# A change to a kernel

A Trainium2 kernel in raw Bass. Each change is traced through the code before it is run; then its result is given, and at the end why.

## The inputs

From the reference program:

~~~python
D_MODEL = 1024
BATCH = 1
SEQ = 1024
DEPTH = 2
CHUNK = 64
N_MEM = 256
EPS = 1e-6
A_HEADS = 8
A_HEAD_DIM = 64
A_WIDTH = A_HEADS * A_HEAD_DIM
IDX_HEADS = 4
IDX_DIM = 64
TOPK_MAX = 256
Q_BLOCK = 128
S5_WIDTH = D_MODEL - A_WIDTH
S5_GROUP = 16
S5_GROUPS = S5_WIDTH // S5_GROUP
S5_STATE = 64
CONV_WIDTH = 3
X_HEADS = 4
X_HEAD_DIM = 128
X_WIDTH = X_HEADS * X_HEAD_DIM
D_FF = 2816
N_EVEN = (DEPTH + 1) // 2
N_ODD = DEPTH // 2
EVEN_SPLIT_SIZES = (A_WIDTH, A_HEAD_DIM, A_HEAD_DIM, IDX_HEADS * IDX_DIM, IDX_DIM, IDX_HEADS, S5_WIDTH)
EVEN_IN = A_WIDTH + 2 * A_HEAD_DIM + IDX_HEADS * IDX_DIM + IDX_DIM + IDX_HEADS + S5_WIDTH
kernel_name = "hybrid_dsa_s5_shortconv_trunk"
~~~

The reference program's inputs, by name, type and shape:

~~~text
x: float32 [1, 1024, 1024]
mem: float32 [1, 256, 1024]
norm_mix: float32 [2, 1024]
norm_x: float32 [2, 1024]
norm_mem: float32 [2, 1024]
norm_ffn: float32 [2, 1024]
even_w_in: float32 [1, 1024, 1476]
even_w_out: float32 [1, 1024, 1024]
a_q_norm: float32 [1, 64]
a_k_norm: float32 [1, 64]
s5_lam_re: float32 [1, 32, 64]
s5_lam_im: float32 [1, 32, 64]
s5_log_step: float32 [1, 32]
s5_b_re: float32 [1, 32, 64, 16]
s5_b_im: float32 [1, 32, 64, 16]
s5_c_re: float32 [1, 32, 16, 64]
s5_c_im: float32 [1, 32, 16, 64]
s5_d: float32 [1, 512]
s5_w_glu: float32 [1, 512, 512]
s5_b_glu: float32 [1, 512]
odd_w_in: float32 [1, 1024, 3072]
odd_conv_w: float32 [1, 3, 1024]
odd_conv_b: float32 [1, 1024]
odd_w_out: float32 [1, 1024, 1024]
x_w_q: float32 [2, 1024, 512]
x_w_kv: float32 [2, 1024, 1024]
x_w_o: float32 [2, 512, 1024]
x_q_norm: float32 [2, 128]
x_k_norm: float32 [2, 128]
f_w_up: float32 [2, 1024, 5632]
f_conv_w: float32 [2, 3, 2816]
f_conv_b: float32 [2, 2816]
f_w_down: float32 [2, 2816, 1024]
~~~

## The kernel

This version passes the check below. Parts that the changes do not touch are left out, as marked.

~~~python
from contextlib import ExitStack
import concourse.bass as bass
from concourse import mybir
F32 = mybir.dt.float32
R32 = mybir.dt.float32r
ACT = mybir.ActivationFunctionType
ALU = mybir.AluOpType
AXX = mybir.AxisListType.X
P = 128
D = 1024
T = 1024
KT = D // P
HALF = 512
# ... lines 14 to 16 left out
AH, AD = 8, 64
IH = 4
S5L = 8
NCH = T // S5L
NG, GC, NS = 32, 16, 64
NPR = NG // 2
# ... lines 23 to 25 left out
FT = FF // P
GRP = 2
NGRP = FT // GRP
OGRP = KT // GRP
EPS = 1e-6
NEG = -1.0e30
VW = AD + IH
TWO_PI = 6.283185307179586
PI_A = 6.28125
PI_B = 0.0019350051879882812
PI_C = TWO_PI - PI_A - PI_B
RAW, WSL = 2, 4
# ... lines 38 to 43 left out
PANEL0, TILE0 = {}, {}
# ... lines 45 to 50 left out
PCOLS = {}
# ... lines 52 to 58 left out
    PCOLS[_n] = _c
    _c += _w
NSMALL = PCOLS["lre"]
NPAR = _c
GROUPED_NORM = {"mlp0": "ffn0", "odd": "mix1", "mlp1": "ffn1"}
NORMS = ["mix0", "x0", "ffn0", "mix1", "x1", "ffn1", "end"]
def norm_base(name, tag):
    before = NORMS[:NORMS.index(tag)]
    if name in ("nb", "diag", "R"):
        return sum(t not in ("x0", "x1") for t in before)
    if name == "x":
        return KT * sum(t != "mix0" for t in before)
# ... lines 71 to 77 stand in the diff
def build(nc, A):
    ctx = ExitStack()
    with ctx:
        sems = {}
        def S(name):
            if name not in sems:
                sems[name] = ctx.enter_context(nc.semaphore(name))
            return sems[name]
# ... lines 86 to 90 left out
        def at(name, shape, dt, offset):
            return nc.alloc_sbuf_tensor_at(name, shape, dt, offset=offset)
        K = 1024
        oX, oGX, oRAW, oWS, oHID = region(32 * K), region(64 * K), region(RAW * 4 * K), region(WSL * 8 * K), region(32 * K)
        oKV, oR, oSQ = region(8 * K), region(4 * K), region(4 * K)
        oT0 = region(4 * (T + 8))
        oT = [oT0] + [region(4 * K) for _ in range(4)]
# ... lines 98 to 101 left out
        X = at("X", [P, KT, T], F32, oX)
        GH = at("GH", [P, KT, T], R32, oGX)
        GL = at("GL", [P, KT, T], R32, oGX + 32 * K)
        RAWS = at("RAWS", [P, RAW, 8, P], F32, oRAW)
# ... lines 106 to 109 left out
        R = at("R", [P, T], F32, oR)
# ... lines 111 to 114 left out
        ident = at("ident", [P, P], F32, oCON)
# ... lines 116 to 125 left out
        cnt = at("cnt", [P, 8], F32, oSM + 64 + 576)
# ... lines 127 to 130 left out
        KK = at("KK", [P, T], F32, oHID + 16 * K)
        IQ = at("IQ", [P, 2, T], F32, oHID + 20 * K)
        IK = at("IK", [P, T], F32, oHID + 28 * K)
# ... lines 134 to 139 stand in the diff
            SC[b] = at(f"SC{b}", [P, (b + 1) * P], F32, o)
            o += 4 * (b + 1) * P
        RL = at("RL", [P, 2, T], F32, o)
        BI = [at(f"BI{i}", [P, T], F32, o + i * 4 * K) for i in range(2)]
# ... lines 144 to 148 left out
        MS = [at(f"MS{i}", [P, T], F32, oT[1 + i]) for i in range(2)]
        PP = [at(f"PP{i}", [P, T], F32, oT[3 + i]) for i in range(2)]
# ... lines 151 to 157 stand in the diff
        WTR = at("WTR", [P, NPR, P], F32, oGX + 32 * K)
        WTI = at("WTI", [P, NPR, P], F32, oGX + 40 * K)
        HR = at("HR", [P, NPR, NCH], F32, oGX + 32 * K)
        HI = at("HI", [P, NPR, NCH], F32, oGX + 40 * K)
        YT = at("YT", [P, 4, S5L, NCH], F32, oGX + 32 * K)
        KS = at("KS", [GC, NG, P], F32, oGX + 48 * K)
        GR = at("GR", [P, NPR, NCH], F32, oGX + 48 * K)
        GI = at("GI", [P, NPR, NCH], F32, oGX + 56 * K)
        YS = at("YS", [P, NG, NCH], F32, oGX + 48 * K)
# ... lines 167 to 174 stand in the diff
        YB = at("YB", [P, 4, T], F32, oT[1])
        ZT = [at(f"ZT{i}", [P, T], F32, oKV + i * 4 * K) for i in range(2)]
        BBR = at("BBR", [P, NPR, GC], F32, oT[0])
        BBI = at("BBI", [P, NPR, GC], F32, oT[0] + 1024)
        BT = at("BT", [P, NPR, GC], F32, oT[0] + 2048)
# ... lines 180 to 192 left out
        PS = nc.alloc_psum_tensor("PS", [P, 8, HALF], F32)
# ... lines 194 to 196 left out
        def bank2(b):
            return PS[:, b:b + 2, :].rearrange("p a b -> p (a b)")
        def par(name, i=0, w=1):
            c = PCOLS[name]
            return PAR[:, c + i:c + i + w]
        UD = nc.dram_tensor("u_bounce", [NG, GC, S5L, NCH], F32, kind="Internal").ap()
        YD = nc.dram_tensor("y_bounce", [NG, GC, S5L, NCH], F32, kind="Internal").ap()
        mm = nc.tensor.matmul
        block = ctx.enter_context(nc.Block())
        @block.sync
# ... lines 207 to 216 stand in the diff
                    sp.wait_ge(S("raw_free"), i * RAW + (s - (RAW - 1)))
                    sp.dma_start(RAWS[:, s, :, :],
                                 rounds[bass.ds(i, 1), s].rearrange("o p k m -> p (o k) m")
                                 ).then_inc(S(f"raw_full{s}"), 16)
        @block.gpsimd
        def _(pool):
            g = nc.gpsimd
            g.memset(ident[:], 0.0).then_inc(S("con"), 1)
            g.memset(ones[:], 1.0).then_inc(S("ones"), 1)
            g.memset(bones[:], 0.0).then_inc(S("con"), 1)
            g.memset(epsc[:, 0:1], EPS).then_inc(S("con"), 1)
            g.memset(epsc[:, 1:2], TWO_PI / 4).then_inc(S("con"), 1)
            g.memset(T0[:], 0.0).then_inc(S("con"), 1)
            pool.wait_ge(S("con"), 5)
            g.affine_select(out=ident[:], in_=ident[:], compare_op=ALU.not_equal, fill=1.0, base=0,
                            pattern=[[-1, P]], channel_multiplier=1).then_inc(S("con"), 1)
# ... lines 233 to 243 stand in the diff
                pool.wait_ge(S("ws_hi"), n + 1)
                g.tensor_tensor(WL[:, s, :, :], RAWS[:, r, :, :], WH[:, s, :, :].bitcast(F32),
                                ALU.subtract).then_inc(S("ws_full"), 1)
                pool.wait_ge(S("ws_full"), n + 1)
                pool.sem_inc(S("raw_free"), 1)
            def split_alone(n):
                pool.wait_ge(S(f"raw_full{n % RAW}"), 16 * (n // RAW + 1))
# ... lines 251 to 284 stand in the diff
            last = NPANEL - (NPANEL - nin) % WSL
            with pool.Fori(nin, last, WSL) as i:
                for s in range(WSL):
                    pool.wait_ge(S(f"raw_full{s % RAW}"), i * (16 // RAW) + 16 * (s // RAW + 1))
                    pool.wait_ge(S("ws_free"), i + (s - WSL + 1))
                    pool.sem_inc(S("split_begun"), 1)
# ... lines 291 to 294 left out
        def _(pe):
            def open_panel(n, it=0):
                pe.wait_ge(S("ws_full"), it + (n + 1))
            def open_acc(t, it=0):
                if not (isinstance(it, int) and t + it < 2):
                    pe.wait_ge(S("acc_free"), it + (t - 1))
            owed = []
            def signal(ins):
                if owed:
                    ins.then_inc(S(owed.pop(0)), 1)
            def settle(t):
                pe.wait_ge(S("acc_full"), t)
                while owed:
                    pe.sem_inc(S(owed.pop(0)), 1)
            def gemm(n, t, hi, lo, kt=KT, k0=0, ready=None, it=0):
# ... lines 310 to 322 left out
                ins.then_inc(S("acc_full"), 1)
            def done_panel():
                owed.append("ws_free")
            def norm_a(tag):
                pe.wait_ge(S("sq"), norm_base("sq", tag) + 1)
                for b in range(NBLK):
                    ins = mm(PS[:, 4, b:b + 1], SQ[:, b * P:(b + 1) * P], ones[:, 0:1], start=True, stop=True)
                ins.then_inc(S("na"), 1)
            def norm_b(tag):
                pe.wait_ge(S("diag"), norm_base("diag", tag) + 1)
# ... lines 333 to 348 stand in the diff
                    n = (b + 1) * P
                    for h in range(IH):
# ... lines 351 to 361 left out
            def memory_sum(l):
                pe.wait_ge(S("me_sq"), l + 1)
                mm(PS[:, 7, 0:M], ones[:], MR[:, 0, :], start=True, stop=True).then_inc(S("me_ss"), 1)
# ... lines 365 to 418 left out
            pe.wait_ge(S("con"), 8)
            pe.wait_ge(S("ones"), 1)
            n0, t0 = PANEL0["in"], TILE0["in"]
            for m in range(12):
                open_panel(n0 + m)
                gemm(n0 + m, t0 + m, GH, GL,
                     ready=(lambda k: pe.wait_ge(S("gx"), k + 1)) if m == 0 else None)
                done_panel()
                if m == 0:
# ... lines 428 to 436 stand in the diff
                    pe.wait_ge(S("q_sq"), j + 1)
                    if j == 0:
# ... lines 439 to 449 left out
            pe.wait_ge(S("w_ready"), 1)
            for i, src in enumerate((WR, WI)):
                for q in range(4):
# ... lines 453 to 456 left out
                        pe.wait_ge(S("q_rms"), 1)
                    for j in range(4):
# ... lines 459 to 465 stand in the diff
                    pe.wait_ge(S("wt_evac"), 5 + q) if rnd == 0 else pe.wait_ge(S("ks_evac"), q + 1)
                    for j in range(4):
# ... lines 468 to 474 left out
            pe.wait_ge(S("us_in"), 8 * 16)
# ... lines 476 to 560 left out
            def grouped(tag, nup, ngrp):
                n0, t0 = PANEL0[tag], TILE0[tag]
                per = nup + 2
                tper = nup + 8
                dn = S("hid")
                def up(n, t, first=False, it=0, tit=0):
                    for j in range(nup):
                        open_panel(n + j, it)
                        gemm(n + j, t + j, GH, GL, it=tit,
                             ready=(lambda k: pe.wait_ge(S("gx"), norm_base("gx", GROUPED_NORM[tag]) + k + 1)) if first and j == 0 else None)
# ... lines 571 to 575 left out
                def down(n, t, buf, hid, it=0, tit=0, hit=0):
# ... lines 577 to 584 left out
                    owed.append("used")
                up(n0, t0, first=True)
# ... lines 587 to 593 stand in the diff
                        up(n1, t1, it=it, tit=tit)
# ... lines 595 to 603 stand in the diff
                    g = 0
                while g < ngrp - 1:
                    up(n1, t1)
                    down(n1 + nup, t1 + nup, g % 2, GRP * (g + 1))
                    n1, t1 = n1 + per, t1 + tper
# ... lines 609 to 676 left out
        def _(act):
            a = nc.scalar
            def gx(tag, k, n=None):
# ... lines 680 to 682 left out
                a.activation(GH[:, k, :], X[:, k, :], ACT.Copy, scale=par(tag, k)).then_inc(S("gh"), 1)
                if k == 0:
                    a.activation(SQ[:], X[:, k, :], ACT.Square).then_inc(S("sqt"), 1)
                else:
                    if k >= 3:
                        act.wait_ge(S("sqa"), norm_base("sqa", tag) + k - 2)
                    a.activation(TT[2 + k % 2][:], X[:, k, :], ACT.Square).then_inc(S("sqt"), 1)
            def norm(tag, both=True):
                act.wait_ge(S("na"), norm_base("na", tag) + 1)
                act.wait_ge(S("con"), 8)
                a.activation(rTa[:], PS[:, 4, 0:NBLK], ACT.Sqrt, bias=epsc[:, 0:1], scale=1.0 / D).then_inc(S("rta"), 1)
                if both:
                    act.wait_ge(S("nb"), norm_base("nb", tag) + 1)
# ... lines 696 to 702 stand in the diff
                    ib = (b - TOPK // P) * IH + h
                    act.wait_ge(S("ix_full"), ib + 1)
                    if ib >= 2:
                        act.wait_ge(S("sc"), ib - 1)
                    a.activation(RL[:, h % 2, 0:n], bank2(4 + 2 * (h % 2))[:, 0:n], ACT.Relu).then_inc(S("rl"), 1)
# ... lines 708 to 718 left out
            a.activation(TT[3][:], bank2(5), ACT.Sqrt, bias=epsc[:, 0:1], scale=1.0 / AD).then_inc(S("k_rms"), 1)
            act.wait_ge(S("q_var"), 1)
            a.activation(fqa[:], fq[:], ACT.Sqrt, bias=epsc[:, 0:1], scale=1.0 / AD).then_inc(S("q_rms"), 1)
# ... lines 722 to 742 stand in the diff
                    a.activation(dst[:, 4 * q:4 * q + 4, :].rearrange("p a b -> p (a b)"), PS[:, 4 + q, :],
                                 ACT.Copy).then_inc(S("wt_evac"), 1)
            for i in range(8):
# ... lines 746 to 749 left out
                dst = KS[:, 2 * pr:2 * pr + 8, :].rearrange("p (a e) b -> p e a b", e=2)[:, e]
                a.activation(dst, PS[0:GC, 4 + q, :].rearrange("p (a b) -> p a b", a=4), ACT.Copy).then_inc(S("ks_evac"), 1)
# ... lines 752 to 758 stand in the diff
                act.wait_ge(S("ys_full"), i + 1)
                pr = rnd * 8 + half * 4
                dst = YS[:, 2 * pr:2 * pr + 8, :].rearrange("p (a e) b -> p e a b", e=2)[:, e]
                a.activation(dst, PS[:, 4 + q, :].rearrange("p (a b) -> p a b", a=4), ACT.Copy).then_inc(S("ys_evac"), 1)
            act.wait_ge(S("ys_evac"), 8)
            for s in range(S5L):
                act.dma_start(YD[:, :, s, :].rearrange("g c j -> c g j"), YS[s * GC:(s + 1) * GC, :, :]).then_inc(S("y_out"), 16)
# ... lines 766 to 768 left out
            for m in range(4):
# ... lines 770 to 772 left out
                a.activation(GH[:, m, :], YB[:, m, :], ACT.Copy).then_inc(S("yb_hi"), 1)
# ... lines 774 to 778 left out
            def exps(i):
# ... lines 780 to 783 left out
                a.activation(PP[i % 2][:, 0:n], MS[i % 2][:, 0:n], ACT.Exp, bias=sm1[:, 2 + i % 2:3 + i % 2],
                             scale=fq[:, i:i + 1], accum_out=sm1[:, 4 + i % 2:5 + i % 2]).then_inc(S("p_exp"), 1)
# ... lines 786 to 856 left out
            def grouped(tag, l, ngrp, nxt):
                hid = S("hh")
                norm(GROUPED_NORM[tag])
                def tile(f, cnt, j, it=0):
                    c = it + cnt
                    if tag == "odd":
                        w2, bias = par("ocw", 16 + f), par("ocb", f)
                    else:
                        c0, c1 = PCOLS[f"fcw{l}"] + 2 * FT, PCOLS[f"fcb{l}"]
                        if isinstance(f, int):
                            w2, bias = PAR[:, c0 + f:c0 + f + 1], PAR[:, c1 + f:c1 + f + 1]
                        else:
                            w2, bias = PAR[:, bass.ds(f + c0, 1)], PAR[:, bass.ds(f + c1, 1)]
                    act.wait_ge(S("sig"), grouped_base("sig", tag) + c + 1)
                    a.activation(TT[1][:], T0[:, 2:T + 2], ACT.Identity, bias=bias, scale=w2).then_inc(S("tap"), 1)
                    if tag != "odd":
                        act.wait_ge(S("conv"), grouped_base("conv", tag) + c + 1)
                        a.activation(TT[1][:], TT[1][:], ACT.Silu).then_inc(S("act"), 1)
                    act.wait_ge(S("h"), grouped_base("h", tag) + c + 1)
                    a.activation(HH[:, j, :], TT[2][:], ACT.Copy).then_inc(hid, 1)
# ... lines 877 to 879 left out
                if pairs > 1:
                    with act.Fori(0, pairs) as i:
                        it = i * (2 * GRP)
# ... lines 883 to 921 left out
        def _(dve):
            v = nc.vector
            chain = [0]
            def link(ins):
                chain[0] += 1
                ins.then_inc(S("dve_chain"), 1)
                dve.wait_ge(S("dve_chain"), chain[0])
# ... lines 929 to 939 left out
            def norm(tag, both=True):
                dve.wait_ge(S("rta"), norm_base("rta", tag) + 1)
                v.reciprocal(rT[:], rTa[:]).then_inc(S("rt"), 1)
# ... lines 943 to 948 left out
            def sq_done(tag):
                dve.wait_ge(S("sqa"), norm_base("sqa", tag) + KT - 1)
                dve.sem_inc(S("sq"), 1)
# ... lines 952 to 955 left out
            dve.wait_ge(S("con"), 8)
            norm("mix0")
# ... lines 958 to 967 stand in the diff
            def take_query(m):
                p = evac(t0 + 3 + m)
                v.tensor_copy(Q[:, m, :], p).then_inc(S("q_copy"), 1)
# ... lines 971 to 977 stand in the diff
                                ALU.mult).then_inc(S("vv"), 1)
            dve.wait_ge(S("vv"), NBLK)
            dve.wait_ge(S("acc_free"), t0 + 4)
            dve.sem_inc(S("v_evac"), 1)
            B0 = TOPK // P
            for b in range(B0, NBLK):
                n = (b + 1) * P
                for h in range(IH):
# ... lines 986 to 990 left out
                    else:
                        dve.wait_ge(S("sc"), ib)
                        v.scalar_tensor_tensor(SC[b][:], RL[:, h % 2, 0:n], iw, SC[b][:], ALU.mult,
                                               ALU.add).then_inc(S("sc"), 1)
# ... lines 995 to 999 left out
            def search(r):
                for b in range(B0, NBLK):
                    ins = v.tensor_scalar(JK[b][:], SC[b][:], col(cand, b).bitcast(F32), 0.0, ALU.is_ge,
                                          ALU.add, accum_out=col(cnt, b))
                link(ins)
                if r == 0:
                    link(v.tensor_scalar(thr[:, 0:NB], cnt[:, 0:NB], TOPK - 0.5, -1.0, ALU.is_lt, ALU.mult))
                    link(v.tensor_scalar(cand[:, 0:NB], thr[:, 0:NB], 1 << 30, None, ALU.bitwise_xor))
                    return
                link(v.tensor_scalar(bit[:, 0:NB], cnt[:, 0:NB], TOPK - 0.5, float(1 << (31 - r)), ALU.is_ge, ALU.mult))
                if r < 31:
                    v.scalar_tensor_tensor(cand[:, 0:NB], thr[:, 0:NB], 1 << (30 - r), bit[:, 0:NB], ALU.bitwise_xor,
                                           ALU.bitwise_xor)
                link(v.tensor_tensor(thr[:, 0:NB], thr[:, 0:NB], bit[:, 0:NB], ALU.bitwise_xor))
            step = 0
# ... lines 1015 to 1022 left out
            dve.sem_inc(S("acc_free"), 1)
# ... lines 1024 to 1029 left out
            for m in range(4):
                p = evac(t0 + 8 + m)
                if m == 1:
                    dve.wait_ge(S("k_rms"), 1)
                    v.reciprocal(TT[2][:], TT[3][:]).then_inc(S("k_r"), 1)
# ... lines 1035 to 1039 left out
                v.tensor_tensor(UP[m % 2][:].rearrange("p s j -> p j s"), p.rearrange("p (j s) -> p j s", s=S5L),
                                R[:].rearrange("p (j s) -> p j s", s=S5L), ALU.mult).then_inc(S("u_evac"), 1)
                dve.wait_ge(S("u_evac"), m + 1)
                dve.sem_inc(S("acc_free"), 1)
                for _ in range(2):
                    search(step)
                    step += 1
# ... lines 1047 to 1111 stand in the diff
            for _ in range(3):
                cmul(nxt_[0], nxt_[1], cur[0], cur[1], cur[0], cur[1], sv(15))
                cur, nxt_ = nxt_, cur
            w = 1
            while w < NCH:
                sh = [P, NPR, w]
                b3 = lambda x: x.rearrange("p (n o) -> p n o", o=1).broadcast_to(sh)
# ... lines 1119 to 1132 left out
            dve.sem_inc(S("ks_d"), 1)
            dve.wait_ge(S("bu_full"), 2)
            dve.wait_ge(S("mm_in"), 8 * 16)
# ... lines 1136 to 1142 left out
            mul(f2(GI), xi, f2(TBR))
            sub(f2(GI), f2(GI), f2(TM))
            for gg in (GR, GI):
# ... lines 1146 to 1151 stand in the diff
            dve.sem_inc(S("ring_back"), 1)
            t0 = TILE0["glu"]
            for m in range(4):
# ... lines 1155 to 1160 left out
                dve.sem_inc(S("acc_free"), 1)
# ... lines 1162 to 1164 left out
                v.tensor_tensor(GL[:, 4 + m, :], z[:], GH[:, 4 + m, :].bitcast(F32), ALU.subtract).then_inc(S("yb"), 1)
# ... lines 1166 to 1228 left out
                    dve.sem_inc(S("acc_free"), 1)
# ... lines 1230 to 1255 left out
                dve.sem_inc(S("acc_free"), 1)
# ... lines 1257 to 1261 left out
                dve.sem_inc(S("acc_free"), 1)
# ... lines 1263 to 1273 left out
                dve.sem_inc(S("acc_free"), 1)
# ... lines 1275 to 1282 left out
                dve.sem_inc(S("acc_free"), 1)
# ... lines 1284 to 1329 left out
            def grouped(tag, l, nup, ngrp, nxt):
                norm(GROUPED_NORM[tag])
                dve.wait_ge(S("R"), norm_base("R", GROUPED_NORM[tag]) + 1)
# ... lines 1333 to 1336 left out
                tper = nup + 8
                def taps(f):
                    if tag == "odd":
                        return par("ocw", f), par("ocw", 8 + f)
                    c0 = PCOLS[f"fcw{l}"]
# ... lines 1342 to 1348 stand in the diff
                    if tag == "odd":
                        v.tensor_tensor(TT[3][:], p, TT[4][:], ALU.mult).then_inc(S("acc_free"), 1)
                        p = evac(t + 1, tit)
                        dve.wait_ge(S("acc_free"), tit + (t + 1))
                        v.tensor_tensor(T0[:, 2:T + 2], p, TT[3][:], ALU.mult).then_inc(S("sig"), 1)
                    else:
                        v.tensor_tensor(T0[:, 2:T + 2], p, R[:], ALU.mult).then_inc(S("sig"), 1)
                    dve.wait_ge(S("sig"), grouped_base("sig", tag) + c + 1)
                    dve.sem_inc(S("acc_free"), 1)
                    dve.wait_ge(S("tap"), grouped_base("tap", tag) + c + 1)
                    v.scalar_tensor_tensor(TT[1][:], T0[:, 1:T + 1], w1, TT[1][:], ALU.mult, ALU.add).then_inc(S("c1"), 1)
                    dve.wait_ge(S("c1"), grouped_base("c1", tag) + c + 1)
                    v.scalar_tensor_tensor(TT[1][:], T0[:, 0:T], w0, TT[1][:], ALU.mult, ALU.add).then_inc(S("conv"), 1)
                    p = evac(t + nup // GRP - 1, tit)
                    v.tensor_tensor(TT[2][:], p, R[:], ALU.mult).then_inc(S("acc_free"), 1)
                    last = "act" if tag != "odd" else "conv"
                    dve.wait_ge(S(last), grouped_base(last, tag) + c + 1)
                    dve.wait_ge(S("acc_free"), tit + (t + nup // GRP))
# ... lines 1367 to 1378 stand in the diff
                pairs = (ngrp - 1) // 2
                t1 = t0 + nup
                if pairs > 1:
                    with dve.Fori(0, pairs) as i:
                        it, tit = i * (2 * GRP), i * (2 * tper)
                        for q in range(2):
# ... lines 1385 to 1391 stand in the diff
                else:
                    g = 0
# ... lines 1394 to 1400 stand in the diff
                if nxt:
                    residual(t1, nxt, None)
# ... lines 1403 to 1413 left out
            dve.sem_inc(S("me_free"), 1)
# ... lines 1415 to 1427 left out
def kernel(**inputs):
# ... lines 1429 to 1432 left out
    I = {k: np.ascontiguousarray(a) for k, a in inputs.items()}
    panels = []
# ... lines 1435 to 1447 left out
    wv = np.concatenate([v, iw], axis=1).reshape(KT, P, VW).transpose(1, 0, 2)
# ... lines 1449 to 1481 left out
    par = np.zeros((P, NPAR), np.float32)
# ... lines 1483 to 1486 left out
        for nm, src in (("mix", "norm_mix"), ("x", "norm_x"), ("mem", "norm_mem"), ("ffn", "norm_ffn")):
# ... lines 1488 to 1520 left out
~~~

## The check

Each version is built for the chip and then run in the instruction-level simulator with its race detector on. The run must end, and the outputs must be finite and agree with the reference within bounds. A version can fail by a data race, a semaphore race, a deadlock, NaN or inf, wrong values, a read of memory that it has not written, or a refusal by the build. The simulator fills memory that was never written with NaN and refuses most reads of bytes that still belong to an earlier tile.

## Change 1, to the kernel above

~~~diff
--- before.py
+++ after.py
@@ -71,7 +71,7 @@
     return len(before) * {"gh": KT, "sqt": KT, "gx": KT, "sqa": KT - 1}.get(name, 1)
 def grouped_base(name, tag):
     if name == "used":
-        return 1 + {"mlp0": 0, "odd": NGRP, "mlp1": NGRP + OGRP}[tag]
+        return {"mlp0": 1, "odd": 1 + NGRP, "mlp1": 2 + NGRP + OGRP}[tag]
     if name == "act":
         return {"mlp0": 0, "mlp1": FT}[tag]
     return {"mlp0": 0, "odd": FT, "mlp1": FT + KT}[tag]
@@ -134,6 +134,7 @@
         WVR = at("WVR", [P, 8, VW], F32, oKV)
         WVH = at("WVH", [P, 8, VW], R32, oKV + 2176)
         WVL = at("WVL", [P, 8, VW], R32, oKV + 2 * 2176)
+        VF = at("VF", [VW, T], F32, oT[1])
         VV = at("VV", [P, NBLK, VW], F32, oR + 4608)
         SC, o = {}, oX
         for b in range(TOPK // P, NBLK):
@@ -151,7 +152,12 @@
         PT = [at(f"PT{i}", [P, T], F32, [oKV, oKV + 4 * K][i]) for i in range(2)]
         UP = [at(f"UP{i}", [P, S5L, NCH], F32, oT[1 + 3 * i]) for i in range(2)]
         US = at("US", [P, NG, NCH], F32, oGX)
-        S5P = at("S5P", [P, NPAR - NSMALL], F32, oR)
+        oS5 = oX + 25344
+        S5P = at("S5P", [P, NPAR - NSMALL], F32, oS5)
+        PW = at("PW", [P, 2, 9, NPR], F32, oS5 + 4 * (NPAR - NSMALL))
+        SV = at("SV", [P, 24, NPR], F32, oS5 + 4 * (NPAR - NSMALL) + 1152)
+        T9A = at("T9A", [P, NPR, 9, GC], F32, oWS + 18432)
+        T9B = at("T9B", [P, NPR, 9, GC], F32, oGX + 48 * K)
         WR = at("WR", [P, NPR, S5L, GC], F32, oGX + 16 * K)
         WI = at("WI", [P, NPR, S5L, GC], F32, oGX + 24 * K)
         MM = at("MM", [P, NG, P], F32, oGX + 16 * K)
@@ -167,8 +173,6 @@
         CPR = at("CPR", [P, NPR, 9, GC], F32, oWS)
         CPI = at("CPI", [P, NPR, 9, GC], F32, oWS + 9216)
         TM = at("TM", [P, NPR, NCH], F32, oWS + 18432)
-        PW = at("PW", [P, 2, 9, NPR], F32, oWS + 26624)
-        SV = at("SV", [P, 24, NPR], F32, oWS + 27776)
         TBR = at("TBR", [P, NPR, NCH], F32, oT[1])
         TBI = at("TBI", [P, NPR, NCH], F32, oT[3])
         D0 = at("D0", [P, NPR, NCH], F32, oKV)
@@ -207,10 +211,11 @@
         def _(sp):
             sp.dma_start(PAR[:], A["par"][:, 0:NSMALL]).then_inc(S("par_in"), 16)
             for k in range(KT):
+                if k in (0, 3):
+                    i = k // 3
+                    sp.dma_start(RAWS[:, i, :, :], A["panels"][i]).then_inc(S(f"raw_full{i}"), 16)
                 sp.dma_start(X[:, k, :], A["xT"][k * P:(k + 1) * P, :]).then_inc(S(f"x_in{k // 2}"), 16)
             sp.dma_start(WVR[:], A["wv"]).then_inc(S("wv_in"), 16)
-            for i in range(RAW):
-                sp.dma_start(RAWS[:, i, :, :], A["panels"][i]).then_inc(S(f"raw_full{i}"), 16)
             rounds = A["panels"].rearrange("(n r) p k m -> n r p k m", r=RAW)
             with sp.Fori(1, NPANEL // RAW) as i:
                 for s in range(RAW):
@@ -233,11 +238,6 @@
             for e in range(2):
                 pool.wait_ge(S("con"), 6 + e)
                 g.memset(bones[e * 64:(e + 1) * 64, e * 64:(e + 1) * 64], 1.0).then_inc(S("con"), 1)
-            pool.wait_ge(S("con"), 8)
-            pool.wait_ge(S("wv_in"), 16)
-            g.tensor_copy(WVH[:], WVR[:]).then_inc(S("wv_hi"), 1)
-            pool.wait_ge(S("wv_hi"), 1)
-            g.tensor_tensor(WVL[:], WVR[:], WVH[:].bitcast(F32), ALU.subtract).then_inc(S("wv"), 1)
             def split(n, s):
                 r = s % RAW
                 g.tensor_copy(WH[:, s, :, :], RAWS[:, r, :, :]).then_inc(S("ws_hi"), 1)
@@ -251,34 +251,30 @@
                 if n >= WSL:
                     pool.wait_ge(S("ws_free"), n - WSL + 1)
                 split(n, n % WSL)
+            pool.wait_ge(S("con"), 8)
             nin = PANEL0["glu"]
             for n in range(nin):
                 split_alone(n)
+                if n == 1:
+                    pool.wait_ge(S("wv_in"), 16)
+                    g.tensor_copy(WVH[:], WVR[:]).then_inc(S("wv_hi"), 1)
+                    pool.wait_ge(S("wv_hi"), 1)
+                    g.tensor_tensor(WVL[:], WVR[:], WVH[:].bitcast(F32), ALU.subtract).then_inc(S("wv"), 1)
             chain = [0]
             def link(ins):
                 chain[0] += 1
                 ins.then_inc(S("pool_chain"), 1)
                 pool.wait_ge(S("pool_chain"), chain[0])
-            def cmul(orr, oi, ar, ai, br, bi, t):
-                link(g.tensor_tensor(t, ai, bi, ALU.mult))
-                link(g.tensor_tensor(orr, ar, br, ALU.mult))
-                link(g.tensor_tensor(orr, orr, t, ALU.subtract))
-                link(g.tensor_tensor(t, ai, br, ALU.mult))
-                link(g.tensor_tensor(oi, ar, bi, ALU.mult))
-                link(g.tensor_tensor(oi, oi, t, ALU.add))
             pool.wait_ge(S("b_bar"), 1)
-            bsh = [P, NPR, GC]
-            cb = lambda x: x.rearrange("p (n o) -> p n o", o=1).broadcast_to(bsh)
-            pp = lambda nm: S5P[:, PCOLS[nm] - NSMALL:PCOLS[nm] - NSMALL + NPR * GC].rearrange("p (n c) -> p n c", c=GC)
-            for s in range(S5L):
-                k = S5L - 1 - s
-                cmul(WR[:, :, s, :], WI[:, :, s, :], cb(PW[:, 0, k, :]), cb(PW[:, 1, k, :]), BBR[:], BBI[:], TM[:, :, 0:GC])
-            pool.sem_inc(S("w_ready"), 1)
-            for k in range(9):
-                cmul(CPR[:, :, k, :], CPI[:, :, k, :], cb(PW[:, 0, k, :]), cb(PW[:, 1, k, :]), pp("cre"), pp("cim"),
-                     TM[:, :, 0:GC])
-            link(g.tensor_scalar(CPI[:], CPI[:], -1.0, 0.0, ALU.mult, ALU.add))
-            pool.sem_inc(S("cp_ready"), 1)
+            pool.wait_ge(S("acc_full"), TILE0["in"] + 12)
+            sh9 = [P, NPR, 9, GC]
+            k4 = lambda i: PW[:, i].rearrange("p k (n o) -> p n k o", o=1).broadcast_to(sh9)
+            c4 = lambda nm: S5P[:, PCOLS[nm] - NSMALL:PCOLS[nm] - NSMALL + NPR * GC].rearrange(
+                "p (n o c) -> p n o c", o=1, c=GC).broadcast_to(sh9)
+            link(g.tensor_tensor(T9B[:], k4(1), c4("cim"), ALU.mult))
+            link(g.tensor_tensor(CPR[:], k4(0), c4("cre"), ALU.mult))
+            link(g.tensor_tensor(CPR[:], CPR[:], T9B[:], ALU.subtract))
+            pool.sem_inc(S("cp_re"), 1)
             pool.wait_ge(S("wt_full"), 8)
             g.memset(MM[:], 0.0).then_inc(S("mm_zero"), 1)
             pool.wait_ge(S("ring_back"), 1)
@@ -333,16 +329,23 @@
                 for h in range(2):
                     ins = mm(PS[:, 5 + h, :], ones[:], TT[4][:, h * HALF:(h + 1) * HALF], start=True, stop=True)
                 ins.then_inc(S("nb"), 1)
-            pe.sem_inc(S("used"), 1)
             NIB = NBLK - TOPK // P
             def values():
                 pe.wait_ge(S("wv"), 1)
+                pe.wait_ge(S("R"), 1)
+                for k in range(KT):
+                    for x, w in ((GH, WVH), (GL, WVH), (GH, WVL)):
+                        for h in range(2):
+                            ins = mm(PS[0:VW, 5 + h, :], w[:, k, :], x[:, k, h * HALF:(h + 1) * HALF],
+                                     start=(k == 0 and w is WVH and x is GH), stop=(k == KT - 1 and w is WVL))
+                            if k == 0:
+                                signal(ins)
+                ins.then_inc(S("vw_raw"), 1)
+            def turn_values():
+                pe.wait_ge(S("vw_copy"), 1)
                 for b in range(NBLK):
-                    for k in range(KT):
-                        for x, w in ((GH, WVH), (GL, WVH), (GH, WVL)):
-                            ins = mm(PS[:, 5 + b // 4, (b % 4) * VW:(b % 4 + 1) * VW], x[:, k, b * P:(b + 1) * P],
-                                     w[:, k, :], start=(k == 0 and w is WVH and x is GH),
-                                     stop=(k == KT - 1 and w is WVL))
+                    ins = nc.tensor.transpose(PS[:, 5 + b // 4, (b % 4) * VW:(b % 4 + 1) * VW],
+                                              VF[:, b * P:(b + 1) * P], ident[0:VW, 0:VW])
                 ins.then_inc(S("vw_full"), 1)
             def indexer():
                 for b in range(NBLK - NIB, NBLK):
@@ -428,9 +431,11 @@
                     norm_a("mix0")
                 if m == 1:
                     norm_b("mix0")
+                if m == 2:
+                    values()
                 if m == 3:
-                    pe.wait_ge(S("vw_go"), 1)
-                    values()
+                    turn_values()
+                if m == 4:
                     indexer()
                 if 4 <= m <= 7:
                     j = m - 4
@@ -459,7 +464,8 @@
                         ins = nc.tensor.transpose(PS[:, b, j * P:(j + 1) * P],
                                                   src[:, 4 * q + j, :, :].rearrange("p s c -> p (s c)"), ident[:])
                     ins.then_inc(S("wt_full"), 1)
-            pe.wait_ge(S("cp_ready"), 1)
+            pe.wait_ge(S("cp_re"), 1)
+            pe.wait_ge(S("cp_im"), 1)
             for rnd in range(2):
                 for q in range(4):
                     e, half = q // 2, q % 2
@@ -587,7 +593,7 @@
                 pairs = (ngrp - 1) // 2
                 n1, t1 = n0 + nup, t0 + nup
                 if pairs > 1:
-                    settle(t1)
+                    owed.append("used")
                     with pe.Fori(0, pairs) as i:
                         it, tit = i * (2 * per), i * (2 * tper)
                         hit = i * (2 * GRP)
@@ -595,9 +601,7 @@
                         down(n1 + nup, t1 + nup, 0, GRP, it, tit, hit)
                         up(n1 + per, t1 + tper, it=it, tit=tit)
                         down(n1 + per + nup, t1 + tper + nup, 1, 2 * GRP, it, tit, hit)
-                        pe.wait_ge(S("acc_full"), tit + (t1 + 2 * tper))
-                        while owed:
-                            pe.sem_inc(S(owed.pop(0)), 1)
+                        assert owed == ["ws_free", "used"]
                     g = 2 * pairs
                     n1, t1 = n1 + g * per, t1 + g * tper
                 else:
@@ -696,7 +700,21 @@
                     a.activation(R[:], bank2(5), ACT.Copy).then_inc(S("R"), 1)
             for k in range(KT):
                 gx("mix0", k)
+            act.wait_ge(S("gx"), KT)
+            act.wait_ge(S("sqt"), KT)
+            act.dma_start(S5P[:], A["par"][:, NSMALL:NPAR]).then_inc(S("s5p"), 16)
             norm("mix0")
+            act.wait_ge(S("s5p"), 16)
+            o = PCOLS["lstep"] - NSMALL
+            a.activation(SV[:, 0, :], S5P[:, o:o + NPR], ACT.Exp).then_inc(S("delta"), 1)
+            act.wait_ge(S("logmag"), 1)
+            a.activation(SV[:, 3, :], SV[:, 1, :], ACT.Exp).then_inc(S("mag"), 1)
+            a.activation(SV[:, 4, :], SV[:, 1, :], ACT.Exp, scale=float(S5L)).then_inc(S("mag"), 1)
+            act.wait_ge(S("angle"), 1)
+            a.activation(SV[:, 8, :], SV[:, 5, :], ACT.Sin).then_inc(S("sincos"), 1)
+            a.activation(SV[:, 9, :], SV[:, 7, :], ACT.Sin).then_inc(S("sincos"), 1)
+            act.wait_ge(S("vw_raw"), 1)
+            a.activation(VF[:], bank2(5)[0:VW], ACT.Copy).then_inc(S("vw_copy"), 1)
             for b in range(TOPK // P, NBLK):
                 n = (b + 1) * P
                 for h in range(IH):
@@ -722,21 +740,11 @@
             for m in range(4):
                 act.wait_ge(S("u_evac"), m + 1)
                 act.dma_start(UD[8 * m:8 * (m + 1)].rearrange("g c s j -> (g c) s j"), UP[m % 2][:]).then_inc(S(f"u_out{m % 2}"), 16)
-            act.dma_start(S5P[:], A["par"][:, NSMALL:NPAR]).then_inc(S("s5p"), 16)
             act.wait_ge(S("u_out0"), 32)
             act.wait_ge(S("u_out1"), 32)
             act.wait_ge(S("acc_full"), TILE0["in"] + 12)
             for s in range(S5L):
-                act.dma_start(US[s * GC:(s + 1) * GC, :, :], UD[:, :, s, :].rearrange("g c j -> c g j")).then_inc(S("us_in"), 16)
-            act.wait_ge(S("s5p"), 16)
-            o = PCOLS["lstep"] - NSMALL
-            a.activation(SV[:, 0, :], S5P[:, o:o + NPR], ACT.Exp).then_inc(S("delta"), 1)
-            act.wait_ge(S("logmag"), 1)
-            a.activation(SV[:, 3, :], SV[:, 1, :], ACT.Exp).then_inc(S("mag"), 1)
-            a.activation(SV[:, 4, :], SV[:, 1, :], ACT.Exp, scale=float(S5L)).then_inc(S("mag"), 1)
-            act.wait_ge(S("angle"), 1)
-            a.activation(SV[:, 8, :], SV[:, 5, :], ACT.Sin).then_inc(S("sincos"), 1)
-            a.activation(SV[:, 9, :], SV[:, 7, :], ACT.Sin).then_inc(S("sincos"), 1)
+                act.dma_start(US[(S5L - 1 - s) * GC:(S5L - s) * GC, :, :], UD[:, :, s, :].rearrange("g c j -> c g j")).then_inc(S("us_in"), 16)
             for i, dst in enumerate((WTR, WTI)):
                 for q in range(4):
                     act.wait_ge(S("wt_full"), 4 * i + q + 1)
@@ -752,7 +760,7 @@
             act.wait_ge(S("ks_d"), 1)
             act.wait_ge(S("mm_zero"), 1)
             for s in range(S5L):
-                act.dma_start(MM[s * GC:(s + 1) * GC, :, s * GC:P], KS[:, :, 0:P - s * GC]).then_inc(S("mm_in"), 16)
+                act.dma_start(MM[(S5L - 1 - s) * GC:(S5L - s) * GC, :, s * GC:P], KS[:, :, 0:P - s * GC]).then_inc(S("mm_in"), 16)
             for i in range(8):
                 rnd, q = i // 4, i % 4
                 e, half = q // 2, q % 2
@@ -958,10 +966,71 @@
             def evac(t, it=0):
                 dve.wait_ge(S("acc_full"), it + (t + 1))
                 return acc(t)
+            sp_ = lambda nm, w: S5P[:, PCOLS[nm] - NSMALL:PCOLS[nm] - NSMALL + w]
+            lre, lim = sp_("lre", NPR), sp_("lim", NPR)
+            sv = lambda i: SV[:, i, :]
+            mul = lambda o, x, y: link(v.tensor_tensor(o, x, y, ALU.mult))
+            add = lambda o, x, y: link(v.tensor_tensor(o, x, y, ALU.add))
+            sub = lambda o, x, y: link(v.tensor_tensor(o, x, y, ALU.subtract))
+            cos, sin = sv(9), sv(8)
+            pr_, pi_ = PW[:, 0], PW[:, 1]
+            def cmul(orr, oi, ar, ai, br, bi, t):
+                mul(t, ai, bi)
+                mul(orr, ar, br)
+                sub(orr, orr, t)
+                mul(t, ai, br)
+                mul(oi, ar, bi)
+                add(oi, oi, t)
+            pp = lambda nm: sp_(nm, NPR * GC).rearrange("p (n c) -> p n c", c=GC)
+            def s5_angle():
+                dve.wait_ge(S("s5p"), 16)
+                dve.wait_ge(S("delta"), 1)
+                v.tensor_tensor(sv(1), lre, sv(0), ALU.mult).then_inc(S("logmag"), 1)
+                mul(sv(2), lim, sv(0))
+                link(v.tensor_scalar(sv(6), sv(2), 1.0 / TWO_PI, 12582912.0, ALU.mult, ALU.add))
+                link(v.tensor_scalar(sv(6), sv(6), -12582912.0, None, ALU.add))
+                link(v.scalar_tensor_tensor(sv(5), sv(6), -PI_A, sv(2), ALU.mult, ALU.add))
+                link(v.scalar_tensor_tensor(sv(5), sv(6), -PI_B, sv(5), ALU.mult, ALU.add))
+                link(v.scalar_tensor_tensor(sv(5), sv(6), -PI_C, sv(5), ALU.mult, ALU.add))
+                link(v.tensor_scalar(sv(5), sv(5), 3.1415925, -3.1415925, ALU.min, ALU.max))
+                link(v.tensor_scalar(sv(7), sv(5), -1.0, None, ALU.mult))
+                link(v.tensor_tensor(sv(7), sv(7), sv(5), ALU.max))
+                v.tensor_scalar(sv(7), sv(7), -1.0, TWO_PI / 4, ALU.mult, ALU.add).then_inc(S("angle"), 1)
+            def s5_powers():
+                dve.wait_ge(S("mag"), 2)
+                dve.wait_ge(S("sincos"), 2)
+                link(v.memset(pr_[:, 0, :], 1.0))
+                link(v.memset(pi_[:, 0, :], 0.0))
+                mul(pr_[:, 1, :], sv(3), cos)
+                mul(pi_[:, 1, :], sv(3), sin)
+                link(v.tensor_scalar(sv(10), pr_[:, 1, :], -1.0, None, ALU.add))
+                mul(sv(11), lre, lre)
+                mul(sv(12), lim, lim)
+                add(sv(11), sv(11), sv(12))
+                link(v.reciprocal(sv(11), sv(11)))
+                mul(sv(12), sv(10), lre)
+                mul(sv(13), pi_[:, 1, :], lim)
+                add(sv(12), sv(12), sv(13))
+                mul(sv(12), sv(12), sv(11))
+                mul(sv(13), pi_[:, 1, :], lre)
+                mul(sv(14), sv(10), lim)
+                sub(sv(13), sv(13), sv(14))
+                mul(sv(13), sv(13), sv(11))
+                for k, w in ((1, 1), (2, 2), (4, 4)):
+                    b3 = lambda x: x[:, k:k + 1, :].broadcast_to([P, w, NPR])
+                    cmul(pr_[:, k + 1:k + 1 + w, :], pi_[:, k + 1:k + 1 + w, :], pr_[:, 1:1 + w, :], pi_[:, 1:1 + w, :],
+                         b3(pr_), b3(pi_), BT[:, 0:w, 0:NPR])
+                bsh = [P, NPR, GC]
+                cb = lambda x: x.rearrange("p (n o) -> p n o", o=1).broadcast_to(bsh)
+                cmul(BBR[:], BBI[:], cb(sv(12)), cb(sv(13)), pp("bre"), pp("bim"), BT[:])
+                dve.sem_inc(S("b_bar"), 1)
             t0 = TILE0["in"]
             for m in range(2):
                 p = evac(t0 + m)
                 v.tensor_copy(IQ[:, m, :], p).then_inc(S("acc_free"), 1)
+                if m == 0:
+                    s5_angle()
+            s5_powers()
             dve.wait_ge(S("R"), 1)
             p = evac(t0 + 2)
             v.tensor_tensor(IK[:], p, R[:], ALU.mult).then_inc(S("acc_free"), 1)
@@ -971,7 +1040,6 @@
                 dve.wait_ge(S("q_copy"), m + 1)
                 dve.sem_inc(S("acc_free"), 1)
             take_query(0)
-            dve.sem_inc(S("vw_go"), 1)
             dve.wait_ge(S("vw_full"), 1)
             for b in range(NBLK):
                 v.tensor_scalar(VV[:, b, :], PS[:, 5 + b // 4, (b % 4) * VW:(b % 4 + 1) * VW], rT[:, b:b + 1], None,
@@ -1047,65 +1115,14 @@
             dve.wait_ge(S("q_rms"), 1)
             link(v.reciprocal(fqa[:], fqa[:]))
             link(v.scalar_tensor_tensor(f3(fq), f3(fqa), AD ** -0.5, bc(rT), ALU.mult, ALU.mult))
-            dve.wait_ge(S("s5p"), 16)
-            sp_ = lambda nm, w: S5P[:, PCOLS[nm] - NSMALL:PCOLS[nm] - NSMALL + w]
-            lre, lim = sp_("lre", NPR), sp_("lim", NPR)
-            sv = lambda i: SV[:, i, :]
-            mul = lambda o, x, y: link(v.tensor_tensor(o, x, y, ALU.mult))
-            add = lambda o, x, y: link(v.tensor_tensor(o, x, y, ALU.add))
-            sub = lambda o, x, y: link(v.tensor_tensor(o, x, y, ALU.subtract))
-            dve.wait_ge(S("delta"), 1)
-            v.tensor_tensor(sv(1), lre, sv(0), ALU.mult).then_inc(S("logmag"), 1)
-            mul(sv(2), lim, sv(0))
-            link(v.tensor_scalar(sv(6), sv(2), 1.0 / TWO_PI, 12582912.0, ALU.mult, ALU.add))
-            link(v.tensor_scalar(sv(6), sv(6), -12582912.0, None, ALU.add))
-            link(v.scalar_tensor_tensor(sv(5), sv(6), -PI_A, sv(2), ALU.mult, ALU.add))
-            link(v.scalar_tensor_tensor(sv(5), sv(6), -PI_B, sv(5), ALU.mult, ALU.add))
-            link(v.scalar_tensor_tensor(sv(5), sv(6), -PI_C, sv(5), ALU.mult, ALU.add))
-            link(v.tensor_scalar(sv(5), sv(5), 3.1415925, -3.1415925, ALU.min, ALU.max))
-            link(v.tensor_scalar(sv(7), sv(5), -1.0, None, ALU.mult))
-            link(v.tensor_tensor(sv(7), sv(7), sv(5), ALU.max))
-            v.tensor_scalar(sv(7), sv(7), -1.0, TWO_PI / 4, ALU.mult, ALU.add).then_inc(S("angle"), 1)
-            dve.wait_ge(S("mag"), 2)
-            dve.wait_ge(S("sincos"), 2)
-            cos, sin = sv(9), sv(8)
-            pr_, pi_ = PW[:, 0], PW[:, 1]
-            link(v.memset(pr_[:, 0, :], 1.0))
-            link(v.memset(pi_[:, 0, :], 0.0))
-            mul(pr_[:, 1, :], sv(3), cos)
-            mul(pi_[:, 1, :], sv(3), sin)
-            link(v.tensor_scalar(sv(10), pr_[:, 1, :], -1.0, None, ALU.add))
-            mul(sv(11), lre, lre)
-            mul(sv(12), lim, lim)
-            add(sv(11), sv(11), sv(12))
-            link(v.reciprocal(sv(11), sv(11)))
-            mul(sv(12), sv(10), lre)
-            mul(sv(13), pi_[:, 1, :], lim)
-            add(sv(12), sv(12), sv(13))
-            mul(sv(12), sv(12), sv(11))
-            mul(sv(13), pi_[:, 1, :], lre)
-            mul(sv(14), sv(10), lim)
-            sub(sv(13), sv(13), sv(14))
-            mul(sv(13), sv(13), sv(11))
-            def cmul(orr, oi, ar, ai, br, bi, t):
-                mul(t, ai, bi)
-                mul(orr, ar, br)
-                sub(orr, orr, t)
-                mul(t, ai, br)
-                mul(oi, ar, bi)
-                add(oi, oi, t)
-            for k, w in ((1, 1), (2, 2), (4, 4)):
-                b3 = lambda x: x[:, k:k + 1, :].broadcast_to([P, w, NPR])
-                cmul(pr_[:, k + 1:k + 1 + w, :], pi_[:, k + 1:k + 1 + w, :], pr_[:, 1:1 + w, :], pi_[:, 1:1 + w, :],
-                     b3(pr_), b3(pi_), BT[:, 0:w, 0:NPR])
-            bsh = [P, NPR, GC]
-            cb = lambda x: x.rearrange("p (n o) -> p n o", o=1).broadcast_to(bsh)
-            pp = lambda nm: sp_(nm, NPR * GC).rearrange("p (n c) -> p n c", c=GC)
-            cmul(BBR[:], BBI[:], cb(sv(12)), cb(sv(13)), pp("bre"), pp("bim"), BT[:])
-            dve.sem_inc(S("b_bar"), 1)
-            while step < 32:
-                search(step)
-                step += 1
+            k4 = lambda i, n: PW[:, i, 0:n, :].rearrange("p k (n o) -> p n k o", o=1).broadcast_to([P, NPR, n, GC])
+            c4 = lambda x, n: x.rearrange("p n (o c) -> p n o c", o=1).broadcast_to([P, NPR, n, GC])
+            cmul(WR[:], WI[:], k4(0, 8), k4(1, 8), c4(BBR[:], 8), c4(BBI[:], 8), T9A[:, :, 0:8, :])
+            dve.sem_inc(S("w_ready"), 1)
+            mul(T9A[:], k4(1, 9), c4(pp("cre"), 9))
+            mul(CPI[:], k4(0, 9), c4(pp("cim"), 9))
+            link(v.scalar_tensor_tensor(CPI[:], CPI[:], -1.0, T9A[:], ALU.mult, ALU.subtract))
+            dve.sem_inc(S("cp_im"), 1)
             link(v.memset(TBR[:, :, 0:1], 1.0))
             link(v.memset(TBI[:, :, 0:1], 0.0))
             cur, nxt_ = (sv(9), sv(8)), (sv(16), sv(17))
@@ -1146,6 +1163,9 @@
                 link(v.tensor_tensor_scan(f2(gg), f2(D0), f2(gg), 0.0, ALU.mult, ALU.add))
             cmul(f2(HR), f2(HI), f2(GR), f2(GI), f2(TBR), f2(TBI), f2(TM))
             dve.sem_inc(S("h_ready"), 1)
+            while step < 32:
+                search(step)
+                step += 1
             for m in range(4):
                 dve.wait_ge(S("yb_hi"), m + 1)
                 v.tensor_tensor(GL[:, m, :], YB[:, m, :], GH[:, m, :].bitcast(F32), ALU.subtract).then_inc(S("yb_split"), 1)
@@ -1342,7 +1362,10 @@
                     if isinstance(f, int):
                         return PAR[:, c0 + f:c0 + f + 1], PAR[:, c0 + FT + f:c0 + FT + f + 1]
                     return PAR[:, bass.ds(f + c0, 1)], PAR[:, bass.ds(f + (c0 + FT), 1)]
-                def tile(f, cnt, j, t, it=0, tit=0, used=None):
+                def add_tile(t, m, tit=0):
+                    p = evac(t + m, tit)
+                    v.tensor_tensor(X[:, m, :], X[:, m, :], p, ALU.add).then_inc(S("acc_free"), 1)
+                def tile(f, cnt, j, t, it=0, tit=0, used=None, meanwhile=None):
                     c = it + cnt
                     w0, w1 = taps(f)
                     p = evac(t, tit)
@@ -1367,12 +1390,13 @@
                     if used is not None:
                         dve.wait_ge(S("used"), grouped_base("used", tag) + used)
                     v.tensor_tensor(TT[2][:], TT[2][:], TT[1][:], ALU.mult).then_inc(S("h"), 1)
+                    if meanwhile is not None:
+                        add_tile(meanwhile, 0, tit)
                     dve.wait_ge(S("hh"), grouped_base("hh", tag) + c + 1)
                     v.tensor_tensor(HL[:, j, :], TT[2][:], HH[:, j, :].bitcast(F32), ALU.subtract).then_inc(S("hid"), 1)
                 def down(t, tit=0):
-                    for m in range(KT):
-                        p = evac(t + m, tit)
-                        v.tensor_tensor(X[:, m, :], X[:, m, :], p, ALU.add).then_inc(S("acc_free"), 1)
+                    for m in range(1, KT):
+                        add_tile(t, m, tit)
                 step = nup // GRP
                 for j in range(GRP):
                     tile(j, j, j, t0 + step * j)
@@ -1385,7 +1409,7 @@
                             for j in range(GRP):
                                 c = GRP * (q + 1) + j
                                 tile(it + c, c, c % (2 * GRP), t1 + q * tper + step * j, it, tit,
-                                     used=i * 2 + q)
+                                     used=i * 2 + q, meanwhile=t1 + q * tper + nup if j == GRP - 1 else None)
                             down(t1 + q * tper + nup, tit)
                     g = 2 * pairs
                     t1 += g * tper
@@ -1394,7 +1418,8 @@
                 while g < ngrp - 1:
                     for j in range(GRP):
                         c = GRP * (g + 1) + j
-                        tile(c, c, c % (2 * GRP), t1 + step * j, used=g if g >= 1 else None)
+                        tile(c, c, c % (2 * GRP), t1 + step * j, used=g if g >= 1 else None,
+                             meanwhile=t1 + nup if j == GRP - 1 else None)
                     down(t1 + nup)
                     t1 += tper
                     g += 1
~~~

### Trace

1. Hunks in order.
 - `grouped_base("used")`: bases 1, 1+NGRP, 2+NGRP+OGRP.
 - `VF` [68, 1024] at `oT[1]`. `S5P`, `PW`, `SV` move to `oX + 25344`. `T9A` at `oWS + 18432`, `T9B` at `oGX + 48K`; the old `PW`/`SV` places go.
 - SP: panels 0 and 1 load before X tiles 0 and 3.
 - Pool: the WV split moves after panel 1; the WR/CP loops become three ops and `cp_re`.
 - PE: the initial `used` goes; `values` gives a [68, 1024] product in banks 5-6 at m=2, `turn_values` transposes it at m=3, `indexer` moves to m=4; PE waits for `cp_re` and `cp_im`; `settle` in `grouped` becomes an owed `used` with an assert.
 - ACT: early S5P DMA and Exp/Sin, the `VF` copy, reversed `US` and `MM` blocks.
 - DVE: S5 work in front of IK; WR/WI/CPI on DVE; late searches after `h_ready`; the first down tile is added inside `tile`.

2. Do the new tenants of oX fit? SC takes (3+4+5+6+7+8)*512 = 16896 bytes. RL and BI add 8192, giving 25088, below 25344. From the printed uses, S5P has three 16-column and four 256-column fields, 1072 columns = 4288 bytes. PW is 1152, SV is 1536. The end is 32320 of 32768. The column table is left out, so any further field is unseen; 448 bytes remain.

3. Is X dead when they are written? They lie in X[:,6] and X[:,7]. ACT does `wait_ge(S("gx"), KT)` and `wait_ge(S("sqt"), KT)` before the DMA. PE treats `gx` as readiness of the split tiles, and `sqt` closes the Square reads. SV(0) is written by ACT after these waits. DVE writes SV(1) after `delta`, and PW after `mag` and `sincos`. All follow from the same waits.

4. Can the early S5 chain lock? ACT: norm, then `s5p`, `delta`, a wait for `logmag`. DVE gives `logmag` after `evac(t0)`, which needs only gemm 0. DVE waits for `mag` 2 and `sincos` 2, which ACT gives before it waits for `vw_raw`. PE reaches `values` after gemm 2, whose accumulator needs `acc_free` 1, given at IQ tile 0. `values` needs `R`, from ACT's norm, and `wv`, from Pool after panel 1. Pool needs `wv_in`, issued ahead of SP's loop. No cycle.

5. Values. The output is `PS[0:VW, 5+h, :]`, stationary [128, 68], moving [128, 512]: one bank each. Each half has one start, for k=0, WVH with GH; halves sit in different banks, so neither clears the other's bits (the Trainium skill's PSUM page gives the zero region as one bank by quadrant). ACT's read of banks 5-6 for R is closed by `pe.wait_ge(S("R"), 1)`. ACT copies 68 rows after `vw_raw`. The transposes wait for `vw_copy`, take [68, 128] with a 68x68 identity and write [128, 68]; four fill 272 columns. DVE multiplies by `rT` per position afterwards, as required. The `signal(ins)` at k=0 only releases panel 2, after its gemm.

6. Does VF meet another user of oT[1]? UP[0] comes after DVE's `vw_full` wait. The squares used TT[2] and TT[3], the norm TT[4]. T0 holds BBR, BBI and BT (3072 bytes) earlier than before; the lines forming the query squares are left out, so their buffer is not visible.

7. `vw_go` is gone. DVE takes query 0 after acc_full 4, then waits for `vw_full`; gemm 3 and `turn_values` precede it on PE. Gemm 4 needs `acc_free` 3, from IK. The indexer's own waits are in left-out lines; DVE gives `v_evac` after the VV reads as before.

8. WR and T9A. T9A is 16*9*16*4 = 9216 bytes, ending at oWS+27648 of 32768. DVE has already evacuated tile 11, so PE has finished all input panels and GH. WR at oGX+16K and US at oGX..16K are disjoint. Pool waits for `acc_full` 12 before T9B and CPR. T9B ends at 57K; KS is written after ks matmuls, which wait for `cp_re`. GR and GI follow `bu_full`, later still.
 The patterns have three free dimensions: PW steps (1, 16, 0), B steps (16, 0, 1), T9A (144, 16, 1). The Trainium skill names three-pattern 3-D layouts for tensor_tensor, so these fit, the partition count being carried apart.

9. Algebra. Old WR block s had power 7-s; now block s has power s. US puts time s in block 7-s, whose power is 7-s: the same product. MM rows for time s also move to block 7-s, with columns still from s*16. CPR = re*cre - im*cim. CPI = -(re*cim) - im*cre, the old negated value. Would the ks matmul miss power zero in WR block 7? Pool clears MM over WR right after `wt_full` 8, so ks cannot read WR in passing code; BBR remains.

10. `w_ready`, `cp_im`: each is raised by DVE after a linked op. `cp_re` follows linked Pool ops. CPR and CPI are disjoint at 9216.

11. `used`. mlp0: NGRP=11, pairs=5. One is owed after the first up, then 11 downs: 12 in total. The waits are 1+i*2+q: first trip 1 (raised in the second up), then 2, which means down 0 is done before slots 0-1 are rewritten. Middle i=2, q=1: 6, down 4 done. Last i=4, q=1: 10, down 8 done. Odd: pairs=1, the else branch, base 12, g=1 waits for 13, down 0. It ends at 16. mlp1 adds one: base 17. All agree.
 The assert: each trip ends with `done_panel` then `used`, and the first up ends with a panel owed then `used`, so entry and exit lists match. The inner lines are left out.
 Ring: only the last panel's `ws_free` is withheld; with four slots the next split does not need it.

12. `meanwhile`: DVE adds down tile 0 after `h` and before `hh`. PE's down needs the previous group's `hid`, already raised, and `acc_free`, raised by this tile's evacuation. It does not need this tile's `hid`. Tiles 0 then 1..7 keep the order and eight increments.

13. Late searches. JK's address is left out. Searches formerly followed BBR and PW, and now also follow D0 and TBR, which are dead or already consumed by the same engine at that point. While they run, YS, YT and YB are filled by others; an overlap of JK with oT would matter, and cannot be seen. `thr` is not needed by the printed S5 output path. SC stays intact.

14. SP and WV: `raw_full0` and `raw_full1` each get one first DMA before SP's loop; its second round waits for `raw_free`. Order is unaffected.

15. Weighing: no printed line shows a fault. The riskiest new access is S5P/PW/SV over X, closed by the `gx` and `sqt` waits; next is JK beside YB, left unseen. A pass is the forecast.

Verdict before the run: it passes the check (chance of passing: 79 in 100).

### Result

The version failed with a data race.

~~~text
RaceCondition: Single-core race (core 0)
WRITE(TBR_133) without proper synchronization with prior op READ(UP0_110) that updates u_out0 to 32, but this WRITE only waited on u_out0 >= 16. The prior op is SDMA packets on HWDGE queue of Activation (qActDynamicHW) engines 0,1,2,3,4,5,6,7,8,9,10,11,12,13,14,15 (#3 on engine 0).
Prior Instruction I-8403 : ACT DMACopy wait:S[u_evac]>=3 out=[dt.float32@u_bounce_set+262144:[[1024, 128], [1, 1024]]] in=[dt.float32@UP0_110_set:[[1024, 128], [1, 1024]]] queue=qActDynamicHW mode=Copy oob_is_err=True cce_op=AluOpType.bypass single_packet=False ant_dge_precooked=True  update:S[u_out0]+=16
Current Instruction I-10072 : DVE Memset out=[dt.float32@TBR_133_set:[[2048, 128], [128, 16]]] mode=Const constant=1065353216  update:S[dve_chain]++1
~~~

## Trying a fix

`TBR` starts at `oT[1]`, the address of `UP[0]`. The message pairs DVE's first `TBR` memset with an ACT DMA that waits for `u_evac` 3: the m=2 store out of `UP[0]`, which brings `u_out0` to 32. DVE is known to have waited only for 16, which covers the m=0 store. Before the change, ACT issued `delta` after waiting for `u_out0` 32 and `u_out1` 32, and DVE waited for `delta` ahead of the memset. Moving that Exp and `s5_angle` to the front removed this order; no trace step noticed it. `TBI` has the same slip: from `oT[3]` its 8 KiB cover `oT[4]`, where `UP[1]` is still being stored for m=3. DVE must wait for both final counts. Directly before the memsets is the latest place that serves both and leaves the early S5 work alone.

~~~diff
--- before.py
+++ after.py
@@ -1124,4 +1124,6 @@
             link(v.scalar_tensor_tensor(CPI[:], CPI[:], -1.0, T9A[:], ALU.mult, ALU.subtract))
             dve.sem_inc(S("cp_im"), 1)
+            dve.wait_ge(S("u_out0"), 32)
+            dve.wait_ge(S("u_out1"), 32)
             link(v.memset(TBR[:, :, 0:1], 1.0))
             link(v.memset(TBI[:, :, 0:1], 0.0))
~~~

Each semaphore gets two stores of 16, so 32 means that both `UP` buffers have been read in full. ACT issues all four stores after `u_evac` counts that DVE raised earlier in its own program, so the waits cannot lock. No address or count changes. The remaining risk is a second fault behind this one: the late searches write `JK`, whose address is left out, and the early `BBR` shares `oT[0]` with uses not shown. Chance of passing: 75 in 100.

The patched version passed the check.

The run passes, so no second fault showed; the patched version was not run on a chip. The patch cures the race: DVE now holds the memsets until both `UP` buffers have been read, and the early S5 work stays. What it gives up is only the overlap of the `TBR` memset with the m=3 store, which reads `UP[1]`; its overlap with the m=2 store was the fault. The wait for `u_out1` could stand just before the `TBI` memset instead. No run tested either wait alone.

## Why change 1 failed

The rule comes from the Trainium skill's DMA page: only the full completion count shows that a DMA is done. Before the change, `dve.wait_ge(S("delta"), 1)` stood after the u tiles and carried both completions to DVE. A chip has the same unordered read and could send corrupted u values.

The trace in hindsight. Step 15 went wrong with "no printed line shows a fault". Step 13 looked at `TBR` only after its last use, when the late searches start. It did not ask what the first write of `TBR` must wait for, and the last reader of `UP[0]` is an ACT-queue DMA, not DVE. Step 6 looked for users that `VF` meets in `oT[1]` and found `UP[0]`, but never paired `UP` with `TBR` or `TBI`. Step 4 followed the moved `delta` chain for a deadlock and never listed what the old place of the wait for it had protected.

The printed lines suffice. The three buffer definitions show the overlaps, and the diff shows the two `u_out` waits ahead of the removed Exp block. After the change no printed signal from ACT to DVE follows those waits before the `TBR` memset: `w_ready` and `cp_im` are DVE's own.

To carry over. When a signal is moved earlier on its engine, list the waits that stood before it there. For each, find which later writes on the waiting engine relied on it, including writes to aliased buffers that the diff leaves untouched.
